# A change to a kernel

A Trainium2 kernel in raw Bass. Each change is traced through the code before it is run; then its result is given, and at the end why.

## The inputs

From the reference program:

~~~python
D_MODEL = 1024
BATCH = 1
SEQ = 1024
DEPTH = 2
RG_WIDTH = D_MODEL // 2
RG_BLOCKS = 8
RG_BLOCK = RG_WIDTH // RG_BLOCKS
CONV_WIDTH = 4
RG_C = 8.0
GLA_HEADS = 4
GLA_VDIM = D_MODEL // 2
GLA_KDIM = GLA_VDIM // 2
GLA_HK = GLA_KDIM // GLA_HEADS
GLA_HV = GLA_VDIM // GLA_HEADS
GLA_LOWRANK = 16
GLA_GATE_TAU = 16.0
GLA_CHUNK = 64
EVEN_IN = 2 * RG_WIDTH + 2 * GLA_KDIM + 2 * GLA_VDIM + GLA_LOWRANK
MIX_WIDTH = RG_WIDTH + GLA_VDIM
FOX_HEADS = 16
FOX_HD = D_MODEL // FOX_HEADS
FOX_BLOCK = 128
ODD_IN = 4 * D_MODEL + FOX_HEADS
D_FF = 4 * D_MODEL
N_EVEN = (DEPTH + 1) // 2
N_ODD = DEPTH // 2
ALPHA = (2 * DEPTH) ** 0.25
BETA = (8 * DEPTH) ** -0.25
LN_EPS = 1e-5
RMS_EPS = 1e-6
DEPTH_2 = 1
D_MIX = D_MODEL
D_A = D_MIX // 2
D_B = D_MIX - D_A
HEADS_A = 4
HEAD_DIM_A = D_A // HEADS_A
HEADS_B = 8
CHUNK = 128
CONV_B_WIDTH = 31
D_FF_2 = 2816
CONV_F_WIDTH = 3
D_IN = 2 * D_A + 2 * D_B
DEEPNORM_ALPHA = (2.0 * DEPTH_2) ** 0.25
_first_inputs = second_inputs
def setup_inputs(seed=0):
    out = dict(first_inputs(seed))
    for name, value in second_inputs(seed + 1).items():
        if name != "x":
            out[name + "_2"] = value
    return out
def setup_inputs(seed=0):
    import zlib
    import numpy as np
    out = dict(_drawn_inputs(seed))
    spreads = {}
    factors = {'ev_conv_b': 2.803,
     'ev_rg_ba': 44.453,
     'ev_rg_bx': 31.743,
     'ev_gla_w_up': 2.748,
     'ev_gla_b_up': 8.0,
     'ev_gla_norm_g': 6.141,
     'od_b_f': 32.28,
     'od_q_norm_g': 8.0,
     'od_k_norm_g': 8.0,
     'mlp_b1': 3.722,
     'mlp_b2': 2.675,
     'ln1_g_2': 2.69}
    for name, (base, spread) in spreads.items():
        noise = np.random.default_rng([zlib.crc32(name.encode()), seed]).standard_normal(out[name].shape)
        drawn = base * np.exp(spread * noise) if base else spread * noise
        out[name] = __import__('jax').numpy.asarray(drawn.astype(out[name].dtype))
    for name, factor in factors.items():
        out[name] = (out[name] * factor).astype(out[name].dtype)
    return out
~~~

## The kernel

This version passes the check below. Parts that the changes do not touch are left out, as marked.

~~~python
from contextlib import ExitStack, contextmanager
import numpy as np
import concourse.bass as bass
from concourse import mybir
F32 = mybir.dt.float32
F32R = mybir.dt.float32r
ALU = mybir.AluOpType
ACT = mybir.ActivationFunctionType
P = 128
D = 1024
SEQ = 1024
HALF = 512
NK = D // P
NT = SEQ // P
# ... lines 15 to 24 left out
NA, ND = 2, 4
# ... lines 26 to 29 left out
        self.eng, self.sem, self.n, self.it, self.per, self.j = eng, sem, start, None, 0, 0
    def enter(self, it, per):
        self.it, self.per, self.j = it, per, 0
# ... lines 33 to 35 left out
        self.it, self.j = None, 0
    def wait_at(self, k):
        v = self.n + self.j + k
        if self.it is None:
            if v > 0:
                self.eng.wait_ge(self.sem, v)
        elif self.per == 0:
            if v > 0:
                self.eng.wait_ge(self.sem, v)
        else:
            assert v > 0, (self.sem, v)
            self.eng.wait_ge(self.sem, self.it * self.per + v)
# ... lines 48 to 57 left out
    def done(self, ins):
        ins.then_inc(self.t.sem, 1)
        self.t.take()
@contextmanager
def rounds(eng, count, *pairs):
    with eng.Fori(0, count) as it:
        for t, per in pairs:
            (t.t if isinstance(t, Chain) else t).enter(it, per)
        yield it
        for t, per in pairs:
            (t.t if isinstance(t, Chain) else t).leave(count)
def param_rows(A):
    r = lambda ap: ap.rearrange("(r q) -> r q", q=P)
    out = {}
    out["c"] = r(A["c"].rearrange("a d -> (a d)"))
    out["ada_b"] = r(A["ada_b"].rearrange("l j n -> (l j n)"))
    out["ln_g"] = r(A["ln_g"].rearrange("l j n -> (l j n)"))
    out["ln_b"] = r(A["ln_b"].rearrange("l j n -> (l j n)"))
# ... lines 76 to 83 stand in the diff
    return out
class Plan:
    def __init__(self):
        self.phases, self.order = {}, []
        self.items = self.tiles = 0
        self.slot_need = {}
        self.after = {}
        self.raw_last = {}
    def add(self, name, count, tiles, items, lead=0):
        ph = dict(name=name, count=count, tiles=tiles, items=items, I=self.items - lead, W=self.tiles)
        T = len(tiles)
        free, first, raws = [], [], []
        last_by_slot = {}
        if items == 0:
            ph["first"] = []
            for j, (_, last, slot, _) in enumerate(tiles):
                before = last_by_slot.get(slot)
                if before is not None:
                    ph["first"].append(before)
                elif slot == 0:
                    ph["first"].append(("w_ready", self.tiles))
                else:
                    ph["first"].append(("gemm_done", self.slot_need.get(slot, 0)))
# ... lines 107 to 130 left out
        for j in range(T):
# ... lines 132 to 135 left out
            else:
                own = max(q for q in range(T) if q % NRAW == r)
                raws.append(max(before, own + 1 - T) if count > 1 else before)
        ph["free"], ph["first"], ph["raws"] = free, first, raws
        for slot, last in last_by_slot.items():
            self.slot_need[slot] = self.items + (count - 1) * items + last + 1
        self.items += count * items
        for j in range(T):
            self.raw_last[j % NRAW] = self.tiles + (count - 1) * T + j
        self.tiles += count * T
        self.phases[name] = ph
        self.order.append(ph)
    def claim(self, slots):
        for s in slots:
            self.slot_need[s + 1] = self.items
NSLOT, NRAW = 9, 2
RES_DVE = {1: 4, 2: 2, 3: 4, 4: 0, 5: 2}
# ... lines 153 to 155 left out
for _n in range(1, 6):
    for _t in range(8):
        _to = XA if _n in SHARED_NORMS and _t in (2, 3) else XH
# ... lines 159 to 164 stand in the diff
def res_pool(n):
    return NT + NT * n - res_dve(n)
def transposition_order():
    norm = lambda n: ([("u", n, 0, k) for k in range(NK)] + [("x", n, i) for i in range(4)] +
                      [("u", n, 1, k) for k in range(NK)])
    gate = lambda g: [("g", g, i) for i in range(2)]
# ... lines 171 to 177 stand in the diff
def odd_step(p, i):
    n = p + 1
    if i >= 5:
        units = [8 + i - 5] if p == 7 else [8 + 2 * (i - 5), 9 + 2 * (i - 5)]
        units = [("o", p, j) for j in units]
    elif p == 0:
# ... lines 184 to 198 left out
for _s in range(64):
    _units, _early, _item = odd_step(_s // 8, _s % 8)
    for _key in _units[0:1] + [_early, _item] + _units[1:2]:
        if _key is not None:
# ... lines 203 to 208 left out
OD_FREED = {}
# ... lines 210 to 246 left out
T_AT = {key: i for i, key in enumerate(transposition_order())}
# ... lines 248 to 259 left out
def build(nc, A, out):
    ctx = ExitStack()
    with ctx:
# ... lines 263 to 269 left out
        X = at("X", [P, NT, D], base)
# ... lines 271 to 275 left out
        PV_W = 768
# ... lines 277 to 283 left out
        PV = small("PV", [P, PV_W])
# ... lines 285 to 291 left out
        EPSL = small("EPSL", [P, 1])
        EPSR = small("EPSR", [P, 1])
        QKG = small("QKG", [P, 2])
        MASKA = small("MASKA", [P, P], F32R)
        MXT, NMX, RSUM, RINV = (small(n, [P, 16]) for n in ("MXT", "NMX", "RSUM", "RINV"))
        BF = small("BF", [16, 1])
        IDENTR = small("IDENTR", [P, P], F32R)
        RS = small("RS", [P, NT])
        BST8 = at("BST8", [P, NT, 12], small0 + 4 * 656)
        MV8 = at("MV8", [P, NT, 2], small0 + 4 * 752)
# ... lines 302 to 309 left out
        PS = nc.alloc_psum_tensor("PS", [P, 8 * HALF], F32)
        bank = lambda i, w=HALF: PS[:, i * HALF:i * HALF + w]
        sems = {}
        def S(name):
            if name not in sems:
                sems[name] = ctx.enter_context(nc.semaphore(name))
            return sems[name]
# ... lines 317 to 322 left out
        n_ptile = (n_prow + P - 1) // P
        N_FIRST = prow["c"].shape[0] + prow["ada_b"].shape[0]
        assert n_ptile * P <= PV_W and n_prow <= 656
        def pv(name, j=0, w=1):
            return PV[:, pcol[name] + j:pcol[name] + j + w]
        vcol = {}
        def vec(name, w=NK):
            if name not in vcol:
                vcol[name] = (sum(x for _, x in vcol.values()), w)
                assert vcol[name][0] + w <= 29 * NK
            a, w = vcol[name]
            return VEC[:, a:a + w]
# ... lines 335 to 440 left out
            plan.add("sp", 1, tiles, len(SP_ITEMS))
# ... lines 442 to 447 left out
            plan.add("ffn", D_FF2 // 256, tiles, 24, lead=8)
# ... lines 449 to 463 left out
        XG = {n: at(f"XG{n}", [P, D], a) for n, (a, _) in rows_at.items()}
        XB = {n: at(f"XB{n}", [P, D], b) for n, (_, b) in rows_at.items()}
# ... lines 466 to 548 left out
        def _(pe):
# ... lines 550 to 565 left out
            def three(out, parts, signal=None):
# ... lines 567 to 570 left out
                mm.then_inc(done if signal is None else signal, 1)
# ... lines 572 to 575 left out
            def half(h):
                return slice(h * HALF, (h + 1) * HALF)
# ... lines 578 to 605 left out
            def out_item(b, tb, mh, parts, signal=None):
# ... lines 607 to 612 left out
                mm.then_inc(done if signal is None else signal, 1)
            def out_rows(rows, halves=(0, 1), between=None):
                for h in halves:
                    for i, (tb, mh) in enumerate(BY_BLOCK[h]):
# ... lines 617 to 619 left out
                        if between is not None:
                            between(i)
            def t_bank(key):
                i = T_AT[key]
                before = T_BEFORE[i]
                if before is not None and before[0] == "u":
                    pe.wait_ge(S(f"u_ready{before[2]}"), NK * before[1] + before[3] + 1)
                elif before is not None:
                    pe.wait_ge(S("t_free"), T_AT[before] + 1)
                return bank(T_BANK[i])
            def t_u(n, h, *ks):
                for k in ks:
# ... lines 632 to 636 left out
                    for t in range(4):
                        mm = pe.transpose(b[:, t * P:(t + 1) * P], X[:, 4 * h + t, k * P:(k + 1) * P], IDENT[:, :])
                    mm.then_inc(S("t_done"), 1)
            def t_vector(key, v):
                b = t_bank(key)
                k0 = key[2] % 2 * 4
                for k in range(4):
                    mm = pe.matmul(b[:, k * P:(k + 1) * P], v[:, k0 + k:k0 + k + 1].broadcast_to([P, P]), IDENT[:, :],
                                   start=True, stop=True, skip_group_check=True)
# ... lines 646 to 652 stand in the diff
                    t_vector(("g", g, j), MOD[:, g, 16:24])
            def ada_columns(sums, col, b=7):
                ada_sum.take()
                for i, s in enumerate(sums):
# ... lines 657 to 672 left out
            for i in range(n_ptile):
# ... lines 674 to 676 left out
            def mlp(l):
# ... lines 678 to 727 left out
                if l == 0:
                    pe.wait_ge(S("t_free"), T_AT["u", 1, 1, 7] + 1)
                pairs = [(w_ready, 8), (a_free, 8), (d_free, 16), (h_ready, 8)] + ([(ada_sum, 2)] if l == 0 else [])
# ... lines 731 to 756 left out
            def even():
# ... lines 758 to 787 left out
                def mod_columns(r):
                    pe.wait_ge(S("t_free"), T_AT["g", 0, 1] + 1)
# ... lines 790 to 925 left out
            def odd(fresh):
# ... lines 927 to 932 left out
                def w_bank(key):
                    before = OD_BEFORE[OD_AT[key]]
                    if before is not None:
                        name, count = OD_FREED[before]
                        pe.wait_ge(S(name), count)
# ... lines 938 to 1063 left out
                pe.wait_ge(S("t_free"), T_AT["g", 2, 1] + 1)
                for s in range(64):
                    units, first, piece = odd_step(s // 8, s % 8)
# ... lines 1067 to 1215 left out
            def ffn(fresh):
# ... lines 1217 to 1233 left out
                t_rows(5, 0, 1)
                up(0, 1)
                t_rows(5, 2, 3)
# ... lines 1237 to 1242 left out
                with rounds(pe, ph["count"] - 1, (w_ready, 6), (a_free, 8), (d_free, 16), (h_ready, 4)) as it:
# ... lines 1244 to 1246 left out
                    for m in range(4):
                        up(0, m)
                    down_half(1, BY_COLUMN[1])
# ... lines 1250 to 1256 stand in the diff
            mlp(0)
            odd(2)
            mlp(1)
            spatial(4)
            ffn(5)
        @block.scalar
        def _(act):
            gd = Tally(act, S("gemm_done"))
            cen, sq_used, tt = Tally(act, S("cen")), Tally(act, S("sq_used"), -2), Tally(act, S("tt"))
            chain = Chain(act, S("act_chain"))
            mine = Tally(act, S("a_free"), NA)
# ... lines 1268 to 1276 left out
            def free(ins):
                ins.then_inc(S("a_free"), 1)
                mine.skip()
            ada_step = Tally(act, S("ada_step"), 6 * NK)
            ada_row = lambda l, j, k, n: A["ada_w"][l, j].rearrange("(k p) m -> p k m", p=P)[:, k:k + n, :]
            def block_stds(h):
                act.wait_ge(S("nv"), nv_done[0] + 1)
# ... lines 1284 to 1286 left out
            nv_done = [0]
            def share_norm(n):
                act.wait_ge(S("nmr"), SHARED_NORMS.index(n) + 1)
                for t in (2, 3):
                    act.activation(X[:, t, :], X[:, t, :], ACT.Identity, bias=NMX[:, t:t + 1],
                                   scale=RS[:, t:t + 1]).then_inc(S("xa"), 1)
            def t_take(key):
                act.wait_ge(S("t_done"), T_AT[key] + 1)
                return bank(T_BANK[T_AT[key]])
            def t_u(n, h, *ks):
                ug, ub = (MOD[:, 0, 8:16], MOD[:, 0, 0:8]) if n == 0 else norm_vec(n)
                for k in ks:
                    b = t_take(("u", n, h, k))
                    act.activation(UH[:, k, half(h)], b, ACT.Identity, bias=col(ub, k), scale=col(ug, k))
                    act.activation(b, b, ACT.Identity, bias=col(ub, k), scale=col(ug, k)).then_inc(S("t_free"), 1)
            def t_rows(n, *js):
                for j in js:
                    b = t_take(("x", n, j))
                    act.activation((XG, XB)[j // 2][n][:, half(j % 2)], b, ACT.Copy).then_inc(S("t_free"), 1)
            def t_gate(g):
                for j in range(2):
                    b = t_take(("g", g, j))
                    act.activation(GROW[:, half(j)], b, ACT.Copy).then_inc(S("t_free"), 1)
# ... lines 1310 to 1319 left out
            for n, ap in prow.items():
# ... lines 1321 to 1328 left out
            for dst, src in rest[2:10]:
                act.dma_start(dst, src).then_inc(S("prow_in"), 16)
# ... lines 1331 to 1333 left out
            act.activation(PV[:, NK:N_FIRST], bank(5)[:, P + NK:P + N_FIRST], ACT.Copy).then_inc(S("pv_ready"), 1)
            for dst, src in rest[10:]:
                act.dma_start(dst, src).then_inc(S("prow_in"), 16)
            act.wait_ge(S("consts"), 1)
            act.activation(IDENTR[:, :], IDENT[:, :], ACT.Copy).then_inc(S("ident_r"), 1)
            act.wait_ge(S("mod_ready"), 1)
            t_u(0, 0, 0, 1, 2, 3)
            act.wait_ge(S("pv_done"), 1)
            act.activation(PV[:, N_FIRST:3 * P], bank(4)[:, N_FIRST:3 * P], ACT.Copy)
            chain.done(act.activation(PV[:, 3 * P:6 * P], bank(5)[:, P:4 * P], ACT.Copy))
            act.sem_inc(S("pv_ready"), 1)
            lam, le, ll = pv("ev_rg_lam", 0, 4), vec("le", 4), vec("ll", 4)
            chain.done(act.activation(le, lam, ACT.Abs))
            chain.done(act.activation(le, le, ACT.Exp, scale=-1.0))
            act.activation(ll, le, ACT.Ln, bias=1.0).then_inc(S("lam_e"), 1)
            def even():
                go = Tally(act, S("gla_o"))
# ... lines 1351 to 1354 left out
                def issue(*js):
                    for j in js:
# ... lines 1357 to 1359 left out
                        src = A["ada_w"][0, 0 if r == 0 else 1].rearrange("(k p) m -> p k m", p=P)
                        m = 2 * D if r == 0 else (r - 1) * D
                        act.dma_start(ADR[j % 3][:, :], src[:, k, m:m + D]).then_inc(S(f"ada_in{j % 3}"), 16)
                def xr(c, h):
# ... lines 1364 to 1367 left out
                    act.activation(XR[:, 3 + h * HALF:3 + (h + 1) * HALF], b, ACT.Copy)
                    free(act.activation(XC[:, half(h)], b, ACT.Identity, bias=pv("ev_conv_b", c),
                                        scale=pv("ev_conv_w", 12 + c)))
# ... lines 1371 to 1380 left out
                def decay(c):
                    mine.wait_at(0)
# ... lines 1383 to 1385 left out
                def root(c):
                    act.wait_ge(S("rg_th"), c + 1)
                    act.activation(TH[:, :], TH[:, :], ACT.Sqrt).then_inc(S("rg_a"), 1)
                def high(c):
# ... lines 1390 to 1392 left out
                    act.activation(MH[:, :], HS[:, :], ACT.Copy).then_inc(S("rg_a"), 1)
                def scale_x(*ts):
                    for t in ts:
                        act.activation(X[:, t, :], X[:, t, :], ACT.Copy, scale=ALPHA_1).then_inc(S("x_ready"), 1)
# ... lines 1397 to 1443 left out
                for p in range(2):
# ... lines 1445 to 1449 left out
                    mine.wait_at(0)
                    chain.done(act.activation(B[2][:, :], B[2][:, :], ACT.Exp, scale=-1.0))
                    act.activation(B[3][:, :], B[2][:, :], ACT.Ln, bias=1.0).then_inc(S("z_ready"), 1)
# ... lines 1453 to 1461 left out
                    act.activation(B[4][:, :], B[4][:, :], ACT.Exp, scale=1 / 16).then_inc(S("exps"), 1)
# ... lines 1463 to 1469 left out
                    def square(u):
                        mine.wait_at(0)
# ... lines 1472 to 1474 left out
                    def root_o(u):
                        act.wait_ge(S("gla_sum"), 4 * p + u + 1)
                        act.activation(GLR[p][:, 4 * u:4 * u + 4], bank(6)[:, 4 * u:4 * u + 4], ACT.Sqrt,
                                       bias=EPSR[:, :], scale=1.0 / P).then_inc(S("gla_std"), 1)
                    def high_o(u):
                        go.take()
                        act.activation(GMH[u % 2][:, half(u // 2)], OO[u][:, :], ACT.Copy).then_inc(S("gmh"), 1)
# ... lines 1482 to 1508 left out
            def mlp(l):
                n = 1 + 2 * l
                def relu(it, h, i):
# ... lines 1512 to 1517 left out
                    mine.wait_at(0)
# ... lines 1519 to 1535 left out
                if l == 0:
                    act.wait_ge(S("x_res"), res_dve(1))
                    act.wait_ge(S("x_ready"), res_pool(1))
                pairs = [(gd, 24), (mine, 8), (h_done, 8)] + ([(ada_step, 16)] if l == 0 else [])
# ... lines 1540 to 1569 left out
            def odd():
                act.wait_ge(S("bf_in"), 16 * 5)
                block_stds(1)
                def fl_out(h):
                    b = w_take(("f", 0, h))
                    act.activation(FC[:, half(h)], b[0:16], ACT.Identity, bias=BF[:, :])
                    act.activation(FE[:, half(h)], b[0:16], ACT.Abs, bias=BF[:, :]).then_inc(S("od_wa"), 1)
# ... lines 1577 to 1592 left out
                def root(key):
# ... lines 1594 to 1597 left out
                    act.activation(q, q, ACT.Exp, scale=-0.5).then_inc(S("od_wa"), 1)
                def v_out(key):
# ... lines 1600 to 1605 left out
                    act.activation(VS0[:, :] if n == 0 else GT[:, HALF:SEQ], b, ACT.Copy).then_inc(S("od_wa"), 1)
                def v_turned(key):
                    _, n, h = key
                    b = w_take(key)
                    if n == 1 and h == 0:
                        act.wait_ge(S("x_res"), res_dve(2))
                        act.wait_ge(S("x_ready"), res_pool(2))
                    act.activation(V[n % 2][:, half(h)], b, ACT.Copy, scale=0.5).then_inc(S("od_wa"), 1)
                def gate_out(key):
# ... lines 1615 to 1618 left out
                    act.activation(GT[:, half(h)], b, ACT.Tanh, scale=0.5).then_inc(S("od_wa"), 1)
# ... lines 1620 to 1636 left out
                def turned(s, h):
# ... lines 1638 to 1641 left out
                    act.activation(PT[h][:, 0:w], bank(2, w), ACT.Copy).then_inc(S("od_pta"), 1)
                def out_hi(p, h):
# ... lines 1644 to 1646 left out
                    act.activation(MOH[h][:, :], GT[:, half(h)], ACT.Copy).then_inc(S("od_mh"), 1)
# ... lines 1648 to 1662 left out
                act.activation(FE[:, :], FE[:, :], ACT.Ln, bias=1.0).then_inc(S("fe_ready"), 1)
# ... lines 1664 to 1682 left out
                for s in range(64):
                    p, i = s // 8, s % 8
                    _, first, piece = odd_step(p, i)
# ... lines 1686 to 1712 left out
            def spatial_loads():
                gd.wait_at(0)
                act.dma_start(WSR[:, :, :], A["w_spatial_2"].rearrange("h t s -> t h s")).then_inc(S("sp_in"), 16)
# ... lines 1716 to 1720 left out
            def spatial():
# ... lines 1722 to 1739 left out
                def v_std(h):
                    act.wait_ge(S("va_var"), h + 1)
                    act.activation(VR[:, :], MV[:, :, 1], ACT.Sqrt, bias=EPSL[:, :]).then_inc(S("va_std"), 1)
# ... lines 1743 to 1748 left out
                def conv_out(c0, h):
                    act.wait_ge(S("sp_tap"), CONV_B * (c0 + 4 * h + 2))
                    for c in (c0, c0 + 1):
                        act.activation(CX[:, c, :], bank(4 + c), ACT.Copy).then_inc(S("sp_cx"), 1)
                def conv_rows(*ts):
                    for t in ts:
                        act.activation(YT[:, t, :], t_take(("c", 0, t)), ACT.Copy).then_inc(S("t_free"), 1)
                def conv_std(h):
                    act.wait_ge(S("lb_var"), h + 1)
                    act.activation(LBR[:, :], MVB[:, :, 1], ACT.Sqrt, bias=EPSL[:, :]).then_inc(S("lb_std"), 1)
                def conv_apply(h):
                    act.wait_ge(S("lb_r"), h + 1)
                    for t in range(4):
                        x = t_take(("c", 1, t)) if h else YT[:, t, :]
                        ins = act.activation(YT[:, t, :], x, ACT.Identity, bias=LBN[:, t:t + 1], scale=LBR[:, t:t + 1])
                        if h:
                            ins.then_inc(S("t_free"), 1)
                    if h:
                        act.wait_ge(S("t_free"), T_AT["c", 1, 3] + 1)
# ... lines 1768 to 1770 left out
                def silus(h, *cs):
                    for c in cs:
# ... lines 1773 to 1775 left out
                        act.activation(VS[:, c, :], b, ACT.Silu, bias=bb, scale=g)\
                            .then_inc(S("t_free"), 1)
                def round_mix(h):
                    for c in range(4):
                        act.wait_ge(S("sp_ty"), 4 * h + c + 1)
                        act.activation(UH[:, c, half(h)], UU[:, c, :], ACT.Copy).then_inc(S("smh"), 1)
# ... lines 1782 to 1786 left out
                act.activation(WST[:, :, :], t_take(("w", 0)).rearrange("p (h t) -> p h t", h=4), ACT.Copy)\
                    .then_inc(S("t_free"), 1)
                gates(0, 1)
                gates(1, 1)
                act.activation(TY[:, :, :], t_take(("s", 0)).rearrange("p (h t) -> p h t", h=4), ACT.Copy)\
                    .then_inc(S("t_free"), 1)
# ... lines 1793 to 1801 left out
                act.wait_ge(S("x_ready"), res_pool(4))
# ... lines 1803 to 1838 left out
            def ffn():
# ... lines 1840 to 1842 left out
                def evict(g, h, between={}):
                    for m in range(4):
# ... lines 1845 to 1847 left out
                        ch = lambda n, r: PV[:, bass.ds(g * 2 + (pcol[n] + 44 * r + (m if m < 2 else 20 + m)), 1)]
                        act.activation(FZ[:, m, 2:2 + HALF], b, ACT.Copy)
                        free(act.activation(FY[:, m, :], b, ACT.Identity, bias=ch("conv_f_b_2", 0),
                                            scale=ch("conv_f_w_2", 2)))
                        for f, *args in between.get(m, []):
# ... lines 1853 to 1857 left out
                    for m in range(2):
                        fp.take()
                        act.activation(FH[:, m, half(h)], FY[:, m, :], ACT.Copy).then_inc(S("fh"), 1)
                evict(0, 0, {0: [(t_rows, 5, 0, 1)], 1: [(t_rows, 5, 2, 3), (t_u, 5, 1, 0, 1)], 2: [(t_u, 5, 1, 2, 3)],
                             3: [(t_u, 5, 1, 4, 5, 6, 7)]})
                with rounds(act, D_FF2 // 256 - 1, (gd, 24), (mine, 8), (h_done, 4), (fc, 8), (fp, 4)) as it:
                    evict(it, 1)
                    gd.skip(8)
# ... lines 1866 to 1883 stand in the diff
            mlp(1)
            spatial()
            ffn()
        @block.vector
        def _(dve):
            gd = Tally(dve, S("gemm_done"))
            stat, std, ns = Tally(dve, S("stat_done")), Tally(dve, S("std")), Tally(dve, S("ns"))
            af = Tally(dve, S("a_free"), NA)
            mine = Tally(dve, S("d_free"), ND)
# ... lines 1893 to 1900 left out
            def free(ins):
                ins.then_inc(S("d_free"), 1)
                mine.skip()
# ... lines 1904 to 1913 left out
            def add_x(order, between=None):
                for i, (tb, mh) in enumerate(order):
                    b = d_bank()
                    x = X[:, tb, half(mh)]
                    free(dve.tensor_tensor(x, b, x, ALU.add))
                    if between is not None:
                        between(i)
            def stats(*tbs, each=False):
                mine.wait_at(0)
                for tb in tbs:
                    for e in range(2):
                        ins = dve.bn_stats(BST8[:, tb, 6 * e:6 * e + 6], X[:, tb, half(e)])
                chain.done(ins)
                for tb in tbs:
                    ins = dve.bn_aggr(MV8[:, tb, :], BST8[:, tb, :])
                    if each or tb % 4 == 3:
                        ins.then_inc(S("nv"), 1)
            def ul_and_stats(n, *tbs):
# ... lines 1932 to 1940 left out
                ins.then_inc(S("nv"), 1)
# ... lines 1942 to 1953 left out
            def ul(n, h, *ks):
                for k in ks:
                    dve.wait_ge(S("t_free"), T_AT["u", n, h, k] + 1)
                    dve.tensor_tensor(UL[:, k, half(h)], bank(T_BANK[T_AT["u", n, h, k]]),
                                      UH[:, k, half(h)].bitcast(F32), ALU.subtract).then_inc(S(f"u_ready{h}"), 1)
            def resid(n, *tbs):
                dve.wait_ge(S("t_free"), T_AT["x", n, 3] + 1)
                for t in tbs:
                    x = X[:, t, :]
                    if (n, t) in XA:
                        dve.wait_ge(S("xa"), XA[n, t])
                    else:
                        dve.wait_ge(S("xh"), XH[n, t])
                    chain.done(dve.tensor_tensor(x, x, XG[n][:, :], ALU.mult))
                    dve.tensor_tensor(x, x, XB[n][:, :], ALU.add).then_inc(S("x_res"), 1)
            def x_ready(n, h):
                if n == 0:
                    dve.wait_ge(S("x_ready"), NT)
                    return
                if h == 0:
                    dve.wait_ge(S("x_res"), res_dve(n))
                dve.wait_ge(S("x_ready"), res_pool(n) - (0 if h else 4))
            ts = lambda out, a, s1, s2, o0, o1=None: chain.done(
                dve.tensor_scalar(out, a, s1, s2, o0, o1) if o1 is not None else dve.tensor_scalar(out, a, s1, s2, o0))
            tt = lambda out, a, b, op: chain.done(dve.tensor_tensor(out, a, b, op))
            def ln_vectors(n, mod, alpha, bias=None, gate=None):
                g, b = (pv("ln_g", (n - 1) * NK, NK), pv("ln_b", (n - 1) * NK, NK)) if n <= 4 else \
                    (pv("ln1_g_2", 0, NK), pv("ln1_b_2", 0, NK))
                ug, ub, xg, xb, t = (vec(f"{s}{n}") for s in ("ug", "ub", "xg", "xb", "tmp"))
# ... lines 1983 to 1988 left out
                if bias is not None:
                    if gate is not None:
                        tt(t, bias, MOD[:, gate, 16:24], ALU.mult)
                        bias = t
# ... lines 1993 to 2039 left out
            dve.tensor_scalar(vec("lam8n", 4), ll, -8.0, None, ALU.mult).then_inc(S("lam_ready"), 1)
            first_modulation(1)
            def even():
# ... lines 2043 to 2096 left out
                def row_stats(i):
                    if i % 2:
                        mine.wait_at(0)
# ... lines 2100 to 2146 left out
                for p in range(2):
# ... lines 2148 to 2175 left out
                    for q in range(4):
                        banks = (ev_bank(("st", p, 2 * q)), ev_bank(("st", p, 2 * q + 1)))
                        for i in range(4):
# ... lines 2179 to 2191 left out
                            else:
                                free(ins)
                                mine.wait_at(0)
# ... lines 2195 to 2241 left out
                ins.then_inc(S("nv"), 1)
# ... lines 2243 to 2247 left out
                mine.wait_at(0)
# ... lines 2249 to 2323 left out
            def odd():
# ... lines 2325 to 2423 left out
                for s in range(64):
# ... lines 2425 to 2449 left out
                    def between():
# ... lines 2451 to 2477 left out
            def spatial():
# ... lines 2479 to 2488 left out
                def conv(c0, h, between):
                    mine.wait_at(0)
                    for i in range(2 * CONV_B):
# ... lines 2492 to 2497 left out
                        elif c0 and i == 0:
                            dve.wait_ge(S("t_free"), T_AT["s", 0] + 1)
# ... lines 2500 to 2504 left out
                            ins = dve.tensor_scalar(y, x, w, pv("conv_b_b_2", c), ALU.mult, ALU.add)
# ... lines 2506 to 2509 left out
                def mask():
                    dve.wait_ge(S("t_free"), T_AT["w", 0] + 1)
                    dve.tensor_tensor(WST[:, :, :], WST[:, :, :], MASKC[:, :].unsqueeze(1).broadcast_to([P, 4, P]),
                                      ALU.mult).then_inc(S("wst_ready"), 1)
                def mix_bias():
                    dve.wait_ge(S("t_free"), T_AT["s", 0] + 1)
# ... lines 2516 to 2532 left out
                def inverse(r, m, mean, sem, h):
                    dve.wait_ge(S(f"{sem}_std"), h + 1)
                    chain.done(dve.reciprocal(r, r))
                    dve.scalar_tensor_tensor(out=m, in0=mean, scalar=-1.0, in1=r, op0=ALU.mult, op1=ALU.mult)\
                        .then_inc(S(f"{sem}_r"), 1)
# ... lines 2538 to 2541 left out
                def conv_stats(h):
                    for t in range(4):
                        key = ("c", h, t)
                        if h:
                            dve.wait_ge(S("t_done"), T_AT[key] + 1)
                        else:
                            dve.wait_ge(S("t_free"), T_AT[key] + 1)
# ... lines 2549 to 2553 left out
                def mixed(h, *cs):
                    for c in cs:
# ... lines 2556 to 2563 left out
                        mine.wait_at(0)
# ... lines 2565 to 2571 left out
                def silu_low(h, *cs):
                    for c in cs:
                        dve.wait_ge(S("t_free"), T_AT["d", h, c] + 1)
# ... lines 2575 to 2623 left out
            def ffn():
# ... lines 2625 to 2630 left out
                def gate_half(g, h, between={}):
                    gd.skip(4)
                    for m in range(4):
                        af.take()
                        w = lambda r: PV[:, bass.ds(g * 2 + (pcol["conv_f_w_2"] + 44 * r + (m if m < 2 else 20 + m)), 1)]
# ... lines 2636 to 2645 left out
                        ul(5, 1, *between.get(m, []))
                def gate_tail(h, i):
                    m = i % 2
                    if i < 2:
                        silu.take()
                        dve.tensor_tensor(FY[:, m, :], FY[:, m, :], FY[:, 2 + m, :], ALU.mult)\
                            .then_inc(S("prod_ready"), 1)
                    else:
# ... lines 2654 to 2666 stand in the diff
                                                        op0=ALU.subtract, op1=ALU.mult))
                    dve.scalar_tensor_tensor(out=x, in0=x, scalar=RS[:, t:t + 1], in1=XB[6][:, :],
                                             op0=ALU.mult, op1=ALU.add).then_inc(S("y_ready"), 1)
                xhat(5, 1)
                gate_half(0, 0, {1: [0, 1], 2: [2, 3], 3: [4, 5, 6, 7]})
                for i in range(4):
                    gate_tail(0, i)
                resid(5, *range(RES_DVE[5]))
                x_ready(5, 0)
                with rounds(dve, D_FF2 // 256 - 1, (gd, 24), (conv, 8), (mine, 16), (af, 8), (silu, 4), (fh, 4),
                            (fch, 16)) as it:
                    gate_half(it, 1)
                    add_x(BY_COLUMN[0], between=lambda i: gate_tail(1, i) if i < 4 else None)
                    gate_half(it + 1, 0)
# ... lines 2681 to 2698 stand in the diff
            mlp(1)
            spatial()
            ffn()
        @block.sync
        def _(sp):
            xin = A["x"].rearrange("a (t p) d -> p (a t) d", p=P)
            ada = A["ada_w"][0, 0].rearrange("(k p) m -> p k m", p=P)
            def first_columns(g):
                for k in range(NK):
                    src = ada[:, k, 0:2 * D].rearrange("p (a b c) -> p a b c", a=2, b=2)[:, :, g, :]
                    sp.dma_start(ADS[g][k // 4][:, k % 4, :].rearrange("p (a c) -> p a c", a=2), src)\
                        .then_inc(S(f"ada0_in{g}{k}"), 16)
            first_columns(0)
            sp.dma_start(X[:, 0:4, :], xin[:, 0:4, :]).then_inc(S("x_in0"), 16)
            small_loads = [(BF[:, :], A["od_b_f"].rearrange("a h -> h a"))]
            small_loads += [(QKG[64 * e:64 * e + 64, i:i + 1], A[n].rearrange("a h -> h a"))
                            for i, n in enumerate(("od_q_norm_g", "od_k_norm_g")) for e in range(2)]
            norm_loads = [(vec(v, 4)[:, c:c + 1], A[n][c:c + 1, :].rearrange("a h -> h a"))
                          for n, v in (("ln_a_g_2", "ag"), ("ln_a_b_2", "ab")) for c in range(4)]
            ready = S("w_ready")
            for ph in plan.order:
                T = len(ph["tiles"])
                if ph["items"] == 0:
                    for (src, _, slot, _), (name, v) in zip(ph["tiles"], ph["first"]):
                        sp.wait_ge(S(name), v)
                        sp.sem_inc(S("load_turn"), 1)
                        for dst, ap in src(0, WR[slot]):
                            sp.dma_start(dst, ap).then_inc(S(f"raw_in{slot}"), 16)
                    continue
                if ph["raw_entry"] is not None:
                    sp.wait_ge(S(ph["raw_entry"][0]), ph["raw_entry"][1])
                def load(it):
                    for j, (src, _, _, _) in enumerate(ph["tiles"]):
                        if j == 2 and ph["name"] == "even":
                            first_columns(1)
                            sp.dma_start(X[:, 4:8, :], xin[:, 4:8, :]).then_inc(S("x_in1"), 16)
                            for dst, a in small_loads:
                                sp.dma_start(dst, a).then_inc(S("bf_in"), 16)
                            for dst, a in norm_loads:
                                sp.dma_start(dst, a).then_inc(S("lna_in"), 16)
                            sp.dma_start(WUP[:, :], A["ev_gla_w_up"][0]).then_inc(S("wup_in"), 16)
                        v = ph["W"] + ph["raws"][j]
                        if it is not None:
                            assert v > 0
                            sp.wait_ge(ready, it * T + v)
                        elif v > 0:
                            sp.wait_ge(ready, v)
                        sp.sem_inc(S("load_turn"), 1)
                        for dst, ap in src(0 if it is None else it, RAW[j % NRAW]):
                            sp.dma_start(dst, ap).then_inc(S(f"land_in{j % NRAW}"), 16)
                if ph["count"] > 1:
                    with sp.Fori(0, ph["count"]) as it:
# ... lines 2751 to 2756 stand in the diff
                    sp.wait_ge(S("y_pool"), t + 1)
                else:
                    sp.wait_ge(S("y_ready"), t - END_POOL + 1)
                sp.dma_start(orow[t], X[:, t, :]).then_inc(S("out_done"), 16)
            sp.wait_ge(S("out_done"), 16 * NT)
        @block.gpsimd
        def _(pool):
            chain = Chain(pool, S("pool_chain"))
            pool.memset(PROW[:, n_ptile - 1, :], 0.0).then_inc(S("prow_zero"), 1)
            for t, v in ((IDENT, 0.0), (ONES, 1.0), (MASKC, 1.0), (MASKG, 1.0),
                         (EPSL, LN_EPS), (EPSR, RMS_EPS), (WGA, 0.0), (WGX, 0.0)):
# ... lines 2768 to 2778 left out
            norms = {"mlp0": 1, "mlp1": 3, "ffn": 5}
# ... lines 2780 to 2783 left out
            def resid(n, first=None, count=NT):
                pool.wait_ge(S("t_free"), T_AT["x", n, 3] + 1)
                first = RES_DVE[n] if first is None else first
                for t in range(first, min(first + count, NT)):
                    if t == 4:
                        pool.wait_ge(S("t_free"), T_AT["u", n, 1, NK - 1] + 1)
                    x = X[:, t, :]
                    for c in pieces(D):
                        ins = pool.tensor_tensor(x[:, c], x[:, c], XG[n][:, c], ALU.mult)
                    px.done(ins)
                    for c in pieces(D):
                        ins = pool.tensor_tensor(x[:, c], x[:, c], XB[n][:, c], ALU.add)
                    ins.then_inc(S("x_ready"), 1)
            raw = {i: Tally(pool, S(f"raw_in{i}")) for i in (0, 1, 2, 3, FL_SLOT)}
            gated = Chain(pool, S("w_gated"))
            land = [Tally(pool, S(f"land_in{i}")) for i in range(NRAW)]
# ... lines 2800 to 2807 stand in the diff
                            resid(4, j - 4, 4)
                        if ph["items"]:
                            r = RAW[j % NRAW]
                            parts = src(0, r)
                            land[j % NRAW].take(16 * len(parts))
# ... lines 2813 to 2821 stand in the diff
                            r = WR[slot]
                            parts = src(0, r)
                            raw[slot].take(16 * len(parts))
                        pool.sem_inc(S("split_turn"), 1)
                        if gate is not None:
                            if it is None and ph["name"] in gates:
                                pool.wait_ge(S("t_free"), T_AT["g", gates[ph["name"]], 1] + 1)
                            dst, g = gate(r)
                            gated.done(pool.tensor_tensor(dst, dst, g, ALU.mult))
                            pool.sem_inc(S("split_turn"), 1)
                        n = sum(int(np.prod(d.shape[1:])) for d, _ in parts)
                        pool.tensor_scalar(WH[slot][:, 0:n], r[:, 0:n], 1.0, 1.0, ALU.mult, ALU.mult).then_inc(S("w_hi"), 1)
                        hi.take()
                        for c in pieces(n):
                            ins = pool.tensor_tensor(WL[slot][:, c], r[:, c], WH[slot][:, c].bitcast(F32), ALU.subtract)
# ... lines 2837 to 2843 stand in the diff
                           for i in range(NRAW)]
                    pairs = [(land[i], per[i]) for i in range(NRAW) if per[i]] + [(hi, T)]
# ... lines 2846 to 2853 stand in the diff
                px.done(pool.tensor_tensor(x, x, XG[6][:, :], ALU.mult))
                pool.tensor_tensor(x, x, XB[6][:, :], ALU.add).then_inc(S("y_pool"), 1)
_INS = ["x", "c", "ada_w", "ada_b", "ln_g", "ln_b", "ev_w_in", "ev_conv_w", "ev_conv_b", "ev_rg_wa", "ev_rg_ba",
        "ev_rg_wx", "ev_rg_bx", "ev_rg_lam", "ev_gla_w_up", "ev_gla_b_up", "ev_gla_norm_g", "ev_w_out", "od_w_in",
        "od_b_f", "od_q_norm_g", "od_k_norm_g", "od_w_out", "mlp_w1", "mlp_b1", "mlp_w2", "mlp_b2", "w_in_2", "b_in_2",
        "ln_a_g_2", "ln_a_b_2", "w_spatial_2", "b_spatial_2", "conv_b_w_2", "conv_b_b_2", "ln_b_g_2", "ln_b_b_2",
        "w_out_2", "b_out_2", "ln1_g_2", "ln1_b_2", "w_up_2", "conv_f_w_2", "conv_f_b_2", "w_down_2", "ln2_g_2",
        "ln2_b_2"]
# ... lines 2862 to 2878 left out
~~~

## The check

Each version is built for the chip and then run in the instruction-level simulator with its race detector on. The run must end, and the outputs must be finite and agree with the reference within bounds. A version can fail by a data race, a semaphore race, a deadlock, NaN or inf, wrong values, a read of memory that it has not written, or a refusal by the build. The simulator fills memory that was never written with NaN and refuses most reads of bytes that still belong to an earlier tile.

## Change 1, to the kernel above

~~~diff
--- before.py
+++ after.py
@@ -76,8 +76,8 @@
     for n in ("ev_conv_b", "ev_rg_ba", "ev_rg_bx", "ev_rg_lam", "ev_gla_b_up", "ev_gla_norm_g", "mlp_b1", "mlp_b2"):
         out[n] = r(A[n].rearrange("l n -> (l n)"))
     out["ev_conv_w"] = r(A["ev_conv_w"].rearrange("l t n -> (l t n)"))
-    for n in ("b_in_2", "conv_b_b_2", "ln_b_g_2", "ln_b_b_2", "b_out_2", "ln1_g_2", "ln1_b_2", "ln2_g_2",
-              "ln2_b_2", "conv_f_b_2"):
+    for n in ("b_in_2", "conv_b_b_2", "ln_b_g_2", "ln_b_b_2", "b_out_2", "ln1_g_2", "ln1_b_2",
+              "conv_f_b_2"):
         out[n] = r(A[n])
     out["conv_b_w_2"] = r(A["conv_b_w_2"].rearrange("t n -> (t n)"))
     out["conv_f_w_2"] = r(A["conv_f_w_2"].rearrange("t n -> (t n)"))
@@ -159,6 +159,7 @@
         _to[_n, _t] = len(_to) + 1
 FL_SLOT = 9
 END_POOL = 3
+FFN_ROWS = [(2, 3), (), (4, 5), (), (6,), (7,)]
 END_ORDER = [3, 0, 1, 2, 4, 5, 6, 7]
 def res_dve(n):
     return sum(RES_DVE[i] for i in range(1, n + 1))
@@ -171,7 +172,7 @@
     out = [("u", 0, h, k) for h in range(2) for k in range(NK)] + gate(0) + gate(1)
     out += norm(1) + norm(2) + gate(2) + gate(3) + norm(3) + norm(4)
     out += [("w", 0), ("s", 0)] + [(s, h, i) for h in range(2) for s in "cd" for i in range(4)] + norm(5)
-    return out + [("x", 6, i) for i in range(4)]
+    return out
 BY_BLOCK = [[(4 * h + t, m) for t in range(4) for m in range(2)] for h in range(2)]
 BY_COLUMN = [[(4 * h + t, m) for m in range(2) for t in range(4)] for h in range(2)]
 OUT_UNITS = BY_BLOCK[0] + BY_BLOCK[1]
@@ -646,7 +647,7 @@
                 mm.then_inc(S("t_done"), 1)
             def t_rows(n, *js):
                 for j in js:
-                    v = (pv("ln2_g_2", 0, NK), pv("ln2_b_2", 0, NK)) if n == 6 else (vec(f"xg{n}"), vec(f"xb{n}"))
+                    v = (vec(f"xg{n}"), vec(f"xb{n}"))
                     t_vector(("x", n, j), v[j // 2])
             def t_gate(g):
                 for j in range(2):
@@ -1250,7 +1251,6 @@
                 for m in range(4):
                     up(1, m)
                 down_half(0, BY_BLOCK[0])
-                t_rows(6, 0, 1, 2, 3)
                 down_half(1, BY_BLOCK[1])
             even()
             t_u(1, 0, *range(NK))
@@ -1866,18 +1866,23 @@
                     evict(it + 1, 0)
                     gd.skip(8)
                 evict(D_FF2 // 256 - 1, 1)
-                t_rows(6, 0, 1, 2, 3)
                 gd.skip(16)
-                for h in range(2):
-                    act.wait_ge(S("nv"), nv_done[0] + 4)
-                    nv_done[0] += 4
-                    act.activation(RS[:, 4 * h:4 * h + 4], MV8[:, 4 * h:4 * h + 4, 1], ACT.Sqrt, bias=EPSL[:, :])\
+                def end_std(t, n):
+                    act.wait_ge(S("nv"), nv_done[0] + n)
+                    nv_done[0] += n
+                    act.activation(RS[:, t:t + n], MV8[:, t:t + n, 1], ACT.Sqrt, bias=EPSL[:, :])\
                         .then_inc(S("ns"), 1)
-                    if h == 0:
-                        act.wait_ge(S("end_r"), 1)
-                        for t in range(END_POOL):
-                            act.activation(X[:, t, :], X[:, t, :], ACT.Identity, bias=NMX[:, t:t + 1],
-                                           scale=RS[:, t:t + 1]).then_inc(S("end_x"), 1)
+                def end_normed(t):
+                    act.wait_ge(S("end_r"), t + 1)
+                    act.activation(X[:, t, :], X[:, t, :], ACT.Identity, bias=NMX[:, t:t + 1],
+                                   scale=RS[:, t:t + 1]).then_inc(S("end_x"), 1)
+                end_std(0, 2)
+                end_normed(0)
+                end_normed(1)
+                end_std(2, 2)
+                end_normed(2)
+                end_std(4, 3)
+                end_std(7, 1)
             even()
             mlp(0)
             odd()
@@ -2654,13 +2659,20 @@
                         fh.take()
                         dve.tensor_tensor(FL[:, m, half(h)], FY[:, m, :], FH[:, m, half(h)].bitcast(F32),
                                           ALU.subtract).then_inc(S("h_ready"), 1)
-                def inverse(h):
+                def inverse(t0, n):
                     ns.take()
-                    r = RS[:, 4 * h:4 * h + 4]
+                    r = RS[:, t0:t0 + n]
                     chain.done(dve.reciprocal(r, r))
-                    if h == 0:
-                        dve.scalar_tensor_tensor(out=NMX[:, 0:4], in0=MV8[:, 0:4, 0], scalar=-1.0, in1=r,
-                                                 op0=ALU.mult, op1=ALU.mult).then_inc(S("end_r"), 1)
+                    for t in range(t0, min(t0 + n, END_POOL)):
+                        dve.scalar_tensor_tensor(out=NMX[:, t:t + 1], in0=MV8[:, t:t + 1, 0], scalar=-1.0,
+                                                 in1=RS[:, t:t + 1], op0=ALU.mult, op1=ALU.mult)\
+                            .then_inc(S("end_r"), 1)
+                def end_stats(t, e, behind):
+                    mine.wait_at(-behind)
+                    return dve.bn_stats(BST8[:, t, 6 * e:6 * e + 6], X[:, t, half(e)])
+                def end_aggr(*ts):
+                    for t in ts:
+                        dve.bn_aggr(MV8[:, t, :], BST8[:, t, :]).then_inc(S("nv"), 1)
                 def final(t):
                     x = X[:, t, :]
                     chain.done(dve.scalar_tensor_tensor(out=x, in0=x, scalar=MV8[:, t, 0:1], in1=XG[6][:, :],
@@ -2681,18 +2693,33 @@
                     x_ready(5, 1)
                     add_x(BY_COLUMN[1], between=lambda i: gate_tail(0, i) if i < 4 else None)
                 gate_half(D_FF2 // 256 - 1, 1)
-                add_x(BY_BLOCK[0], between=lambda i: gate_tail(1, i) if i < 4 else None)
-                stats(0, 1, 2, 3, each=True)
-                dve.wait_ge(S("t_free"), T_AT["x", 6, 3] + 1)
-                add_x(BY_BLOCK[1][0:2])
-                inverse(0)
-                for t in range(END_POOL, 4):
+                add_x(BY_BLOCK[0], between=lambda i: gate_tail(1, i) if i < 4 else end_stats((i - 4) // 2, i % 2, 3))
+                for t in (2, 3):
+                    for e in range(2):
+                        ins = end_stats(t, e, 0)
+                chain.done(ins)
+                end_aggr(0, 1, 2, 3)
+                for t in range(4, 8):
+                    i = 2 * (t - 4)
+                    add_x(BY_BLOCK[1][i:i + 2])
+                    if t == 4:
+                        inverse(0, 2)
+                        inverse(2, 2)
+                    for e in range(2):
+                        ins = end_stats(t, e, 0)
+                    if t == 6:
+                        chain.done(ins)
+                        end_aggr(4, 5, 6)
+                    elif t == 7:
+                        chain.done(ins)
+                        end_aggr(7)
+                dve.wait_ge(S("row6_in"), 32)
+                final(3)
+                inverse(4, 3)
+                for t in range(4, 7):
                     final(t)
-                add_x(BY_BLOCK[1][2:8])
-                stats(4, 5, 6, 7, each=True)
-                inverse(1)
-                for t in range(4, 8):
-                    final(t)
+                inverse(7, 1)
+                final(7)
             even()
             mlp(0)
             odd()
@@ -2751,6 +2778,10 @@
                         load(it)
                 else:
                     load(None)
+            sp.wait_ge(S("x_res"), res_dve(5))
+            sp.wait_ge(S("x_ready"), res_pool(5))
+            for dst, name in ((XG[6], "ln2_g_2"), (XB[6], "ln2_b_2")):
+                sp.dma_start(dst[:, :], A[name].unsqueeze(0).broadcast_to([P, D])).then_inc(S("row6_in"), 16)
             orow = out.rearrange("a (t p) d -> (a t) p d", p=P)
             for i, t in enumerate(END_ORDER):
                 if t < END_POOL:
@@ -2800,8 +2831,11 @@
             hi = Tally(pool, S("w_hi"))
             for ph in plan.order:
                 T = len(ph["tiles"])
-                def split(it):
+                def split(it, after=0):
                     for j, (src, _, slot, gate) in enumerate(ph["tiles"]):
+                        if it is None and after:
+                            for t in FFN_ROWS[j]:
+                                resid(5, t, 1)
                         if j == 5 and ph["name"] == "odd":
                             resid(2)
                         if j in (4, 8) and ph["name"] == "sp":
@@ -2813,9 +2847,9 @@
                             if it is None and slot in ph["entry"]:
                                 name, v = ph["entry"].pop(slot)
                                 pool.wait_ge(S(name), v)
-                            v = ph["I"] + (ph["first"] if it is None else ph["free"])[j]
+                            v = ph["I"] + (ph["free"] if after else ph["first"])[j] + after * ph["items"]
                             if it is not None:
-                                pool.wait_ge(S("gemm_done"), it * ph["items"] + (v + ph["items"]))
+                                pool.wait_ge(S("gemm_done"), it * ph["items"] + v)
                             elif v > 0:
                                 pool.wait_ge(S("gemm_done"), v)
                         else:
@@ -2837,7 +2871,10 @@
                         ins.then_inc(ready, 1)
                 ready = S("w_ready")
                 split(None)
-                if ph["name"] in norms:
+                peeled = 1 if ph["name"] == "ffn" else 0
+                if peeled:
+                    split(None, 1)
+                elif ph["name"] in norms:
                     resid(norms[ph["name"]])
                 if ph["count"] > 1:
                     per = [16 * sum(len(t[0](0, RAW[0])) for j, t in enumerate(ph["tiles"]) if j % NRAW == i)
@@ -2846,8 +2883,9 @@
                     n_gated = sum(t[3] is not None for t in ph["tiles"])
                     if n_gated:
                         pairs.append((gated, n_gated))
-                    with rounds(pool, ph["count"] - 1, *pairs) as it:
-                        split(it)
+                    with rounds(pool, ph["count"] - 1 - peeled, *pairs) as it:
+                        split(it, 1 + peeled)
+            pool.wait_ge(S("row6_in"), 32)
             for t in range(END_POOL):
                 pool.wait_ge(S("end_x"), t + 1)
                 x = X[:, t, :]
~~~

### Trace

1. The diff in order.
- `param_rows` loses `ln2_g_2` and `ln2_b_2`.
- `FFN_ROWS` is new, with six entries.
- Transposition order, PE `t_rows`, PE ffn and ACT ffn lose the `("x", 6, i)` items.
- ACT end: `end_std` and `end_normed` touch RS, NMX, X and semaphores nv, ns, end_r, end_x.
- DVE: `inverse(t0, n)`, `end_stats`, `end_aggr` and a new ending touch BST8, MV8, RS, NMX, X.
- SP: two broadcast DMAs fill XG[6] and XB[6] and raise `row6_in`.
- Pool: `split(it, after)`, one ffn trip peeled with `resid(5, t, 1)` inside, and a wait on `row6_in`.

2. Pool peel. Old loop wait: `it*items + I + free + items`. New peeled trip: `I + free[j] + 1*items`, which is old it=0. New loop: `split(it, 2)` waits `it*items + I + free + 2*items`, which is old it=1 at it=0. The count is 11, so 1 + 1 + 9 trips. For the other phases `after` is 1 and the value is the old one. T is 6 (`w_ready, 6`), matching the six FFN_ROWS. That closes.

3. Can the rows inside the peel deadlock? Rows 2,3 come before tile 0 and wait on x5 transposes. PE makes those between the first `up` calls, which need only trip-0 tiles. Rows 4 and 5 come before tile 2; t=4 waits for u(5,1,7), which PE also makes before its loop. DVE `x_ready(5, 0)` needs `res_pool(5)-4`, met by rows 2 and 3. Rows 6 and 7 come before tiles 4 and 5, so x_ready still reaches 8+40-12=36. No cycle is visible.

4. DVE statistics behind the adds. In `add_x(BY_BLOCK[0], ...)`, i=4 gives t=0, e=0 with five frees issued and three allowed outstanding, so adds 0 and 1 are done; add 0 is needed. i=5: three done, add 1 needed. i=6: four done, add 2 needed. i=7: five done, add 3 needed. Rows 2 and 3 use behind 0. `chain.done(ins)` precedes the `bn_aggr`s. These reads are ordered.

5. nv, ns and end_r. nv rises 4, 3, 1; ACT asks for 2, 2, 3, 1, total 8. ACT: std(0,2) gives ns 1, then waits end_r 1 and 2. DVE `inverse(0, 2)` gives both after ns 1. ACT then makes std(2,2), DVE `inverse(2, 2)` raises end_r to 3. `end_std(4, 3)` waits for nv 7 and `end_std(7, 1)` for nv 8; DVE takes ns 3 and 4 after both. For `inverse(4, 3)` the range(4, 3) is empty. No hang. RS is rewritten by reciprocal only after ns, and ACT reads it after end_r.

6. XG[6] and XB[6] by DMA. SP waits `x_res >= 12` and `x_ready >= 36`, so all readers of XG[5] and XB[5] are past. The addresses `rows_at` are left out; if row 6 lies over row 5's bytes this is ordered, and otherwise nothing printed tells. Readers wait for 32, the full count of both DMAs on one semaphore, so partial counts cannot satisfy it. The source is a repeated read, which the Trainium skill's DMA page allows. The parameters are 1-D (`"(r q) -> r q"`), so `unsqueeze(0).broadcast_to([P, D])` fits.

7. Parameter rows. Does removing 16 rows alter anything beyond offsets? Count before: c 8, ada_b 4x24=96, ln_g 32, ln_b 32: 168. Even and mlp vectors: 4+4+4+4+2, norm_g 4 (or 1 if stored per head), b1 64, b2 16: 102 (99), giving 270. ev_conv_w 16: 286. Second-program vectors: b_in 16, conv_b_b 4, ln_b 4+4, b_out 8, ln1 8+8, ln2 8+8, conv_f_b 44: 112, giving 398. conv_b_w 31x4=124: 522. conv_f_w 3x44=132: 654 (651). This satisfies `n_prow <= 656`, and n_ptile = ceil(654/128) = 6.
After: 638 (635), and n_ptile = ceil(638/128) = 5. The tile count crosses 640 under either shape of norm_g.

8. Who depends on six tiles? PE transposes `for i in range(n_ptile)`, so now tiles 0 to 4. Pool memsets `PROW[:, n_ptile - 1, :]`, now tile 4. ACT is not changed: `act.activation(PV[:, 3 * P:6 * P], bank(5)[:, P:4 * P], ACT.Copy)`. PV columns 384..767 come from bank 5 columns 128..511: tile 3 at 128..255, tile 4 at 256..383, tile 5 at 384..511. With n_ptile 5 no iteration makes tile 5, so bank 5 columns 384..511 have no printed writer.

9. Could an earlier write cover those columns? The first-tile copy uses bank 5 columns P+NK..P+N_FIRST, i.e. 136..231. The ada sums default to bank 7. `t_u(0, 0, 0, 1, 2, 3)` runs before this copy on ACT, with T_BANK left out; a bank holding PV tiles would have been in conflict. The bodies at 657 to 676 are left out, so a stray writer cannot be excluded, but none is shown. The gemm phases come later. The ACT copy therefore reads PSUM that is still at its fill of NaN.

10. Does the value matter? PV columns 640..767 carry no parameter now (638 rows). BST8 starts at column 656 and MV8 at 752, both written by DVE before use. The NaN would thus not reach the output; the fault is the read itself, early and on every schedule.

11. Zeroing order: tile 4 is now the memset target while DMAs of conv_b_w_2 and conv_f_w_2 land in it. The waits on `prow_zero` are in left-out lines 1310 to 1319 and cannot be judged.

12. Weighing. The ending, the peel and the row DMAs close on the printed waits, apart from row 6's unseen address. The certain change is that six parameter tiles become five while ACT still copies three tiles from bank 5. The forecast is a read of never-written PSUM at the `PV[:, 3 * P:6 * P]` copy, met near the start. A report as NaN on the way is the nearest alternative, and a pass is possible if the simulator tolerates the unused NaN columns or an unseen line writes them.

Verdict before the run: it reads memory that it has not written, or goes out of bounds (chance of passing: 32 in 100).

### Result

The version read memory that it had not written, or went out of bounds.

~~~text
RuntimeError: Attempt to read data for psum tensor PS (id: 1) accessed memory that's partially uninitialized
~~~

## Trying a fix

Steps 8 and 9 found it: the refused tensor PS is read at bank(5)[:, P:4 * P], whose columns 384 to 511 lost their writer when n_ptile fell to 5. The copy must end with the tiles made, so its bounds should follow n_ptile; padding the parameters would only restore an empty tile.

~~~diff
--- before.py
+++ after.py
@@ -1341,5 +1341,5 @@
             act.wait_ge(S("pv_done"), 1)
             act.activation(PV[:, N_FIRST:3 * P], bank(4)[:, N_FIRST:3 * P], ACT.Copy)
-            chain.done(act.activation(PV[:, 3 * P:6 * P], bank(5)[:, P:4 * P], ACT.Copy))
+            chain.done(act.activation(PV[:, 3 * P:n_ptile * P], bank(5)[:, P:(n_ptile - 2) * P], ACT.Copy))
             act.sem_inc(S("pv_ready"), 1)
             lam, le, ll = pv("ev_rg_lam", 0, 4), vec("le", 4), vec("ll", 4)
~~~

With n_ptile 5 both sides are 256 columns: PV 384 to 639 and bank 5 columns 128 to 383, where tiles 3 and 4 likely stand. The 638 parameter rows stay covered, and no printed line reads PV columns beyond them as a parameter. Semaphore counts are unchanged. A remaining risk was hidden by the early stop: the bytes under row 6. It rests on left-out lines, and a pass is more likely than not. Chance of passing: 76 in 100.

The patched version passed the check.

The pass bears out the shortened copy with the new ending, the peel and the row DMAs left in place; the patched version was not run on a chip. The patch cures the fault, since the stray read is gone, and it gives up no part of the change and adds no wait. That tiles 3 and 4 stand in columns 128 to 383 was taken from left-out lines. No other printed copy has a bound that outruns the tiles.

## Why change 1 failed

The rule comes from the simulator: PSUM must be written before it is read. In the passing kernel 654 (or 651) rows made six tiles, and the sixth, with its memset of the last PROW tile, protected the fixed copy.

On a chip, not run, stale PSUM would likely land in PV columns 640 to 767. No parameter uses them, and BST8 and MV8, from offset 656, are written by `bn_stats` and `bn_aggr` before use, so likely only the checker objects.

The trace in hindsight. The real cause was reached. Step 7 decided it, by counting 654 rows before and 638 after across the 640 boundary, and step 8 followed that to the fixed `6 * P`. Both counts hold when recounted. Step 11 is false in one detail: with the rows packed in the order of `param_rows`, its own counts put `conv_b_w_2` at rows 382 to 505 after the change, so only `conv_f_w_2` (506 to 637) reaches tile 4, which starts at row 512.

Steps 3, 6, 9 and 11 leaned on left-out lines: PE's full transposes, the addresses in `rows_at`, other writers of bank 5, and the waits on `prow_zero`. The first message names only PS, but the pass with the shortened copy settles the doubt in step 9: no left-out line had written all of the columns that the patch drops. The patched version passes with the peel, the new ending and the row DMAs unchanged, so the doubts of steps 3, 6 and 11 led to no failure in the simulator.

To carry over. When a change removes entries from a packed parameter table, recompute the tile count derived from it and compare it with every copy that still has a literal tile bound, since the read can outrun what PE now writes to PSUM.
